# A change to a kernel

A Trainium2 kernel in Tile. Each change is traced through the code before it is run; then its result is given, and at the end why.

## The inputs

From the reference program:

~~~python
D_MODEL = 2048
BATCH = 1
SEQ = 256
DEPTH = 1
MIX_WIDTH = D_MODEL
HEAD_DIM = 128
DSWA_HEADS = (MIX_WIDTH // 2) // HEAD_DIM
DSWA_CONFIGS = ((128, 1), (512, 4), (2048, 16))
ROT_DIM = HEAD_DIM // 4
ROPE_THETA = 500000.0
MLA_HEADS = (MIX_WIDTH // 2) // HEAD_DIM
Q_LORA_RANK = 512
KV_LORA_RANK = 512
QK_NOPE_DIM = 128
QK_ROPE_DIM = 64
V_HEAD_DIM = 128
D_FF = 4 * D_MODEL
Q_BLOCK = 128
NORM_EPS = 1e-6
NEG_INF = -1e30
A_WIDTH = DSWA_HEADS * HEAD_DIM
IN_SPLITS = (A_WIDTH, 2 * A_WIDTH, 3 * A_WIDTH,
             3 * A_WIDTH + Q_LORA_RANK,
             3 * A_WIDTH + Q_LORA_RANK + KV_LORA_RANK)
IN_COLS = 3 * A_WIDTH + Q_LORA_RANK + KV_LORA_RANK + QK_ROPE_DIM
OUT_ROWS = DSWA_HEADS * HEAD_DIM + MLA_HEADS * V_HEAD_DIM
MIX_WIDTH_2 = D_MODEL
ATTN_WIDTH = MIX_WIDTH_2 // 2
ATTN_HEADS = ATTN_WIDTH // HEAD_DIM
KV_HEADS = 2
GQA_GROUP = ATTN_HEADS // KV_HEADS
WINDOW = 128
ATTN_BLOCK = 128
ROPE_THETA_2 = 10000.0
GLA_HEADS = 4
GLA_DECAY_RANK = 16
def setup_inputs(seed=0):
    out = dict(first_inputs(seed))
    for name, value in second_inputs(seed + 1).items():
        if name != "x":
            out[name + "_2"] = value
    return out
def setup_inputs(seed=0):
    import zlib
    import numpy as np
    out = dict(_drawn_inputs(seed))
    spreads = {}
    factors = {'norm1_g_2': 4.58,
     'attn_q_norm_g_2': 8.0,
     'attn_k_norm_g_2': 8.0,
     'attn_sink_2': 8.0,
     'gla_ba_fwd_2': 5.989,
     'gla_ba_bwd_2': 6.583,
     'gla_out_norm_g_2': 8.0,
     'norm2_g_2': 5.801,
     'conv_b_2': 6.298}
    for name, (base, spread) in spreads.items():
        noise = np.random.default_rng([zlib.crc32(name.encode()), seed]).standard_normal(out[name].shape)
        drawn = base * np.exp(spread * noise) if base else spread * noise
        out[name] = __import__('jax').numpy.asarray(drawn.astype(out[name].dtype))
    for name, factor in factors.items():
        out[name] = (out[name] * factor).astype(out[name].dtype)
    return out
~~~

## The kernel

This version passes the check below. Parts that the changes do not touch are left out, as marked.

~~~python
import math
from contextlib import ExitStack
import numpy as np
import concourse.bass as bass
import concourse.tile as tile
from concourse import mybir
from concourse._compat import with_exitstack
F32 = mybir.dt.float32
F32R = mybir.dt.float32r
BF16 = mybir.dt.bfloat16
I32 = mybir.dt.int32
AF = mybir.ActivationFunctionType
ALU = mybir.AluOpType
AX = mybir.AxisListType
PSUM = bass.MemoryType.PSUM
P = 128
T = 256
D = 2048
NC = 16
EPS = 1e-6
NEG = -1e30
G_PRE1, G_CQ, G_CKV, G_PRE2, G_PRE3, G_PRE4, G_BAF, G_BAB, G_CW, G_CB = (
# ... lines 23 to 26 left out
B_WM, B_COS, B_SIN = 0, 512, 768
B_N = 1024
def _constants():
    i = np.arange(P)[:, None]
    j = np.arange(P)[None, :]
    def causal(f):
        return np.concatenate([f(i, j), f(i + P, j), f(i + P, j + P)], axis=1)
# ... lines 34 to 53 left out
    ca = np.concatenate([dmask, cnt, cmask, perm, irow, icol], axis=1).astype(np.float32)
    wm = []
    for tb in range(2):
        rel = np.arange(T)[None, :] - (tb * P + i)
        wm.append(np.where(np.abs(rel) <= 128, 0.0, NEG))
    inv = (1.0 / (10000.0 ** (np.arange(64) / 64.0)).astype(np.float32)).astype(np.float32)
    cos, sin = [], []
    for tb in range(2):
        ang = (np.arange(P) + tb * P).astype(np.float32)[:, None] * inv[None, :]
        ang = ang.astype(np.float32).astype(np.float64)
        cos += [np.cos(ang), np.cos(ang)]
        sin += [-np.sin(ang), np.sin(ang)]
    cb = np.concatenate(wm + cos + sin, axis=1).astype(np.float32)
    same = (i // 64) == (j // 64)
    mf = (same & (i <= j)).astype(np.int32)
# ... lines 69 to 75 stand in the diff
    wraw = ctx.enter_context(tc.tile_pool(name="wraw", bufs=3))
    whl = ctx.enter_context(tc.tile_pool(name="whl", bufs=6))
    big = ctx.enter_context(tc.tile_pool(name="big", bufs=12))
    cst = ctx.enter_context(tc.tile_pool(name="cst", bufs=1))
    scr = ctx.enter_context(tc.tile_pool(name="scr", bufs=2))
    sml = ctx.enter_context(tc.tile_pool(name="sml", bufs=4))
    psb = ctx.enter_context(tc.tile_pool(name="psb", bufs=5, space=PSUM))
    drm = ctx.enter_context(tc.tile_pool(name="drm", bufs=1, space=bass.MemoryType.DRAM))
    pss = ctx.enter_context(tc.tile_pool(name="pss", bufs=3, space=PSUM))
    def slot(shape, dt, name):
        return big.tile(shape, dt, tag="s8", name=name)
    def scratch(shape, name, dt=F32):
        return scr.tile(shape, dt, tag="t2", name=name, bufs=10)
    def junk():
        return scr.tile([P, 512], BF16, tag="junk", name="junk", bufs=2)
    def col(n, name):
        return sml.tile([P, n], F32, tag="col", name=name, bufs=24)
    def bankb(name):
        return psb.tile([P, 512], F32, tag="b", name=name)
    def banks(name):
        return pss.tile([P, 512], F32, tag="s", name=name)
    def mm(ps, lhsT, rhs, start, stop):
        nc.tensor.matmul(ps, lhsT, rhs, start=start, stop=stop, skip_group_check=True)
    def flip(ps, src, start):
        nc.tensor.matmul(ps, src, ident, start=start, stop=True, is_transpose=True, skip_group_check=True)
    def bcast_rows(src, n):
        return bass.AP(tensor=src.tensor, offset=src.offset, ap=[[0, P], [1, n]])
    ident = cst.tile([P, P], F32, tag="ident", name="ident")
    gains = cst.tile([P, G_N], F32, tag="gains", name="gains")
    mhalf = cst.tile([P, 4], F32, tag="mhalf", name="mhalf")
    hpi = cst.tile([P, 1], F32, tag="hpi", name="hpi")
    one = cst.tile([P, 1], F32, tag="one", name="one")
    nc.sync.dma_start(gains[:, :G_PRE2], a["gains"][:, :G_PRE2])
    nc.vector.memset(mhalf, -0.5)
    nc.vector.memset(one, 1.0)
    nc.vector.memset(hpi, math.pi / 2)
# ... lines 112 to 118 stand in the diff
            for i in range(min(WIDTH, len(self.todo))):
                try:
                    next(self.todo[i][1])
# ... lines 122 to 128 stand in the diff
        def flush(self, keys=None):
            while any(keys is None or k in keys for k, _ in self.todo):
                self.step()
    side = Side()
    def split(hi, lo, src):
        nc.scalar.copy(hi, src)
        return nc.vector.tensor_sub(lo, src, hi.bitcast(F32))
    def rstd(ss, n, width):
        v = col(n, "v")
        nc.vector.tensor_scalar(v, ss, 1.0 / width, EPS, op0=ALU.mult, op1=ALU.add)
        r = col(n, "r")
        nc.gpsimd.tensor_tensor(r, v, mhalf[:, :n], op=ALU.pow)
        return r
    def token_sum(ps, parts, start, stop):
        n = len(parts)
        for tb in range(2):
            for i, q in enumerate(parts):
                mm(ps[:, tb:tb + 1], q[:, tb * P:(tb + 1) * P], one, start and tb == 0 and i == 0,
                   stop and i == n - 1)
    def new_T(n, name):
        tiles = [slot([P, 4, 2, T], F32R, f"{name}{j}") for j in range((n + 3) // 4)]
# ... lines 150 to 155 left out
    def spread(r):
        ps = banks("spr")
        for tb in range(2):
            mm(ps[:, tb * P:(tb + 1) * P], r[:, tb:tb + 1].to_broadcast([P, P]), ident, tb == 0, True)
# ... lines 160 to 162 left out
    def scaled_split(hi, lo, src, g):
        nc.scalar.activation(hi, src, AF.Copy, scale=g)
        return nc.vector.scalar_tensor_tensor(lo, src, g, hi.bitcast(F32), op0=ALU.mult, op1=ALU.subtract)
    def w_parts(nk, n, loads, pieces=1, first=False, fold=None):
        raw = wraw.tile([P, nk, n], F32, tag="raw", name="raw")
        q = nk // pieces
        for i in range(pieces):
            if first:
                fetch_xT(i, 1)
            for o, m, src in loads:
                nc.sync.dma_start(raw[:, i * q:(i + 1) * q, o:o + m],
                                  src[i * q * P:(i + 1) * q * P].rearrange("(k p) n -> p k n", p=P))
        h = nk // max(2, pieces)
        for i in range(nk // h):
            if first:
                split_xT(i)
            hi = whl.tile([P, h, n], F32R, tag="hi", name="whi")
            lo = whl.tile([P, h, n], F32R, tag="lo", name="wlo")
            r = raw[:, i * h:(i + 1) * h]
            if fold is None:
                split(hi, lo, r)
# ... lines 184 to 191 stand in the diff
            kk = min(ktile, nk - k0)
            if before is not None:
                before(k0)
            for part in w_parts(kk, *loads_of(ks[k0], kk),
                                pieces=pieces if k0 == 0 else 2 if pieces > 1 and k0 == ktile else 1,
                                first=pieces > 1 and k0 == 0, fold=None if fold is None else fold + k0):
                yield [(k0 + k == 0, k0 + k == nk - 1, *hl(xT, ks[k0 + k]),
                        *([hl2(xT, ks[k0 + k])] if both else []), wh, wl) for k, wh, wl in part]
    def rows_mm(ps, tb, part, n=512):
        s = slice(tb * P, (tb + 1) * P)
        o = ps[tb][:, :n]
        for first, last, xh, xl, wh, wl in part:
            mm(o, xh[:, s], wh, first, False)
            mm(o, xh[:, s], wl, False, False)
            mm(o, xl[:, s], wh, False, last)
    def proj_b(xT, ks, loads_of, evac, n=512, before=None, fold=None):
        ps = [bankb(f"pb{tb}") for tb in range(2)]
        for part in stream(xT, ks, loads_of, before=before, fold=fold):
            for e in part:
                for tb in range(2):
                    rows_mm(ps, tb, [e], n)
        for tb in range(2):
            evac(tb, ps[tb])
    TRAIL = LEAD = 8
    def proj_last(xT, ks, loads_of, evac, done0=None, mid=None, before=None):
        ps = [bankb(f"pb{tb}") for tb in range(2)]
        held, k = [], 0
        for part in stream(xT, ks, loads_of, before=before):
# ... lines 220 to 223 left out
            else:
                rows_mm(ps, 0, part)
                held.append(part)
# ... lines 227 to 230 left out
        for i, part in enumerate(held):
            if i == len(held) - 1 and mid:
# ... lines 233 to 235 left out
    def proj_first(xT, ks, loads_of, flips, evac, n=512, fold=None):
        ps = [bankb(f"pb{tb}") for tb in range(2)]
        parts = stream(xT, ks, loads_of, fold=fold)
        got = [next(parts), next(parts)]
        flips(0, 1)
        rows_mm(ps, 0, got[0], n)
        got.append(next(parts))
        flips(0, 2)
        rows_mm(ps, 0, got[1], n)
        got.append(next(parts))
# ... lines 246 to 260 left out
        for tb in range(2):
            evac(tb, ps[tb])
    def flipper(hT, src_of):
        def flips(tb, j):
            ps = banks("fl")
            src = src_of(tb, j)
            for i in range(4):
                flip(ps[:, i * P:(i + 1) * P], src[:, i * P:(i + 1) * P], i == 0)
            hi = hT[j][:, :, 0, tb * P:(tb + 1) * P]
            lo = hT[j][:, :, 1, tb * P:(tb + 1) * P]
            pv = ps.rearrange("p (c t) -> p c t", t=P)
            split(hi, lo, pv)
        return flips
    def col4(j):
        return slice(j * 512, (j + 1) * 512)
    def mean_of(ss, n, pre, extra=None):
        t = col(1, "mt")
        nc.vector.reduce_sum(t, ss[:, :n], axis=AX.X)
        if extra is None:
            nc.vector.tensor_scalar(pre, t, 1.0 / D, EPS, op0=ALU.mult, op1=ALU.add)
        else:
            nc.vector.scalar_tensor_tensor(pre, t, 1.0 / D, extra, op0=ALU.mult, op1=ALU.add)
    def last_rstd(ss, pre):
        v = col(1, "lv")
        nc.vector.scalar_tensor_tensor(v, ss, 1.0 / D, pre, op0=ALU.mult, op1=ALU.add)
        r = col(1, "lr")
        nc.gpsimd.tensor_tensor(r, v, mhalf[:, :1], op=ALU.pow)
        return r
    def sum_squares(src, res):
        ss = col(2, "ssq")
        for tb in range(2):
            s4 = col(4, "ss4")
            for j in range(4):
                nc.scalar.activation(junk(), src[tb][:, col4(j)], AF.Square, accum_out=s4[:, j:j + 1])
                yield
            nc.vector.reduce_sum(ss[:, tb:tb + 1], s4, axis=AX.X)
            yield
        res.append(rstd(ss, 2, D))
    def proj_a(xT, ks, loads_of, evac, n=512, ktile=4, before=None, pieces=1, fold=None):
        ps = [bankb(f"pa{b}") for b in range(n // 256)]
        def body(part):
            for m in range(n // P):
                o = ps[m // 2][:, (m % 2) * T:(m % 2) * T + T]
                c = slice(m * P, (m + 1) * P)
                for first, last, xh, xl, wh, wl in part:
                    mm(o, wh[:, c], xh, first and m % 2 == 0, False)
                    mm(o, wh[:, c], xl, False, False)
                    mm(o, wl[:, c], xh, False, last)
        for part in stream(xT, ks, loads_of, ktile, before, pieces, fold=fold):
            body(part)
        evac(ps)
    turn = [0]
    def proj_m(xT, ks, loads_of, evac, fold=None):
        turn[0] ^= 1
        ps = [banks(f"pm{b}") if turn[0] and b < 3 else bankb(f"pm{b}") for b in range(4)]
# ... lines 316 to 324 left out
    def cols_of(w, c0, n=512):
        return lambda k, kk: (n, [(0, n, w[k * P:(k + kk) * P, c0:c0 + n])])
    def evac_hl(dst, c, ps):
        hi, lo = hl(dst, c)
        nc.scalar.copy(hi, ps)
        nc.vector.tensor_sub(lo, ps, hi.bitcast(F32))
    hT = new_T(NC, "hT")
    xT = [slot([P, 8, T], F32, f"xT{j}") for j in range(2)]
    def chunk(tiles, c, n=1):
# ... lines 334 to 364 left out
        ps = banks("st")
# ... lines 366 to 381 left out
        for tb in range(2):
# ... lines 383 to 411 left out
        nc.scalar.activation(cos_t, ang, AF.Sin, bias=hpi, scale=-1.0)
# ... lines 413 to 420 left out
    def latent(c0, g0, name, **kw):
        dst = new_T(4, name)
        rs = []
        def evac(ps):
            sq = [scratch([P, 2, T], "lsq") for _ in range(2)]
            for c in range(4):
                src = ps[c // 2][:, (c % 2) * T:(c % 2) * T + T]
# ... lines 428 to 447 left out
    side.rate = 1
# ... lines 449 to 455 left out
        ps = banks("rp")
# ... lines 457 to 465 left out
    raw = wraw.tile([P, NC, 64], F32, tag="raw", name="raw")
    nc.sync.dma_start(raw, w_in[:, 4096:4160].rearrange("(k p) n -> p k n", p=P))
    ps = bankb("kr")
    for i in range(2):
        hi = whl.tile([P, 8, P], F32R, tag="hi", name="whi")
        lo = whl.tile([P, 8, P], F32R, tag="lo", name="wlo")
# ... lines 472 to 490 left out
    for pr in range(4):
        raw = wraw.tile([P, 4, 2, 192], F32, tag="raw", name="raw")
        nc.sync.dma_start(raw.rearrange("p k h n -> p k (h n)"),
                          a["w_uq"][:, pr * 384:(pr + 1) * 384].rearrange("(k p) n -> p k n", p=P))
        ps = [bankb("uq0"), bankb("uq1")]
        for i in range(2):
            hi = whl.tile([P, 2, 384], F32R, tag="hi", name="whi")
            lo = whl.tile([P, 2, 384], F32R, tag="lo", name="wlo")
# ... lines 499 to 520 left out
    mixes = {}
    def mix_for(chunk):
        j = chunk // 4
        if j not in mixes:
            mixes[j] = new_T(4, f"mix{j}_")
        return mixes[j]
    def attend(qT, kT, extra, v_of, scale, mask, cnt, chunk):
        ps = banks("sc")
        for i, (o, q0, nk) in enumerate(((0, 0, P), (P, P, T))):
# ... lines 530 to 540 left out
        nm = col(2, "nm")
        sm = col(2, "sm")
        rs = col(2, "rs")
# ... lines 544 to 548 left out
        for i, r in enumerate(rng):
            if cnt is None:
                nc.scalar.activation(e[:, r], s[:, r], AF.Exp, bias=nm[:, i:i + 1], accum_out=sm[:, i:i + 1])
            else:
                nc.scalar.activation(e[:, r], s[:, r], AF.Exp, bias=nm[:, i:i + 1])
                nc.vector.scalar_tensor_tensor(e[:, r], e[:, r], 1.0, cnt[:, r], op0=ALU.mult, op1=ALU.mult,
                                               accum_out=sm[:, i:i + 1])
# ... lines 556 to 560 left out
        pt = banks("pt")
# ... lines 562 to 565 left out
        pT = scratch([P, 384], "pT")
        nc.scalar.copy(pT, pt[:, :384])
        yield
        po = banks("po")
# ... lines 570 to 579 left out
    side.rate = RATE1
    for pr in range(4):
# ... lines 582 to 601 left out
        for tb in range(2):
            nc.scalar.activation(vb[:, tb, pr * 256:(pr + 1) * 256], pv[:, tb * T:(tb + 1) * T], AF.Copy,
                                 scale=rkv[:, tb:tb + 1])
# ... lines 605 to 608 left out
        nc.scalar.activation(dst, ps, AF.Copy, scale=r1[0][:, tb:tb + 1])
# ... lines 610 to 619 left out
    def heads_T(nat, nh, dst_of):
        for h0 in range(0, nh, 2):
            ps = banks("hT")
            for h in range(2):
                for tb in range(2):
                    flip(ps[:, h * T + tb * P:h * T + (tb + 1) * P],
                         nat[tb][:, (h0 + h) * P:(h0 + h + 1) * P], h == 0 and tb == 0)
            nc.scalar.copy(dst_of(h0), ps.rearrange("p (h t) -> p h t", t=T))
    for nm in ("q", "k"):
        qkT[nm] = slot([P, 8, T], F32, f"a_{nm}T")
    def proj_qk(nm, c0, blk):
        nat = {}
# ... lines 632 to 636 left out
    for blk in range(2):
# ... lines 638 to 644 left out
    for blk in range(2):
        proj_b(hT, range(NC), cols_of(w_in, 2048 + blk * 512),
               lambda tb, ps: nc.scalar.activation(va[:, tb, blk * 512:(blk + 1) * 512], ps, AF.Copy,
                                                   scale=r1[0][:, tb:tb + 1]))
        for h in range(4):
            side.add(4 * blk + h, dswa(4 * blk + h))
    xN = [slot([P, D], F32, f"xn{tb}") for tb in range(2)]
    gp = slot([P, D], F32, "gp1")
    nc.sync.dma_start(gp, bcast_rows(a["norm_attn_post"], D))
    for tb in range(2):
        nc.sync.dma_start(xN[tb], a["x"][tb * P:(tb + 1) * P, :])
    yg = [slot([P, D], F32, f"yg{tb}") for tb in range(2)]
    MK = [8, 9, 10, 11, 12, 13, 14, 15, 0, 1, 2, 3, 4, 5, 6, 7]
    mix = [None] * 4
    def need(k0):
        side.flush(MK[k0:k0 + 4])
        for j in mixes:
            mix[j] = mixes[j][0]
    def bank3(ps):
        return ps.rearrange("p (m t) -> p m t", t=T)
    class Post:
        def __init__(self, xN, yg, ss, pre):
            self.xN, self.yg, self.ss, self.pre = xN, yg, ss, pre
        def chain(self, tb):
            r = last_rstd(self.ss[tb][:, 3:4], self.pre[tb])
            for j in range(4):
                x = self.xN[tb][:, col4(j)]
                nc.vector.scalar_tensor_tensor(x, self.yg[tb][:, col4(j)], r, x, op0=ALU.mult, op1=ALU.add)
        def src(self, tb, j):
            return self.xN[tb][:, col4(j)]
    def sums():
        return [col(4, f"ss{tb}") for tb in range(2)], [col(1, f"pre{tb}") for tb in range(2)]
    ss, pre = sums()
    hT = new_T(NC, "hT")
    post = Post(xN, yg, ss, pre)
    flips = flipper(hT, post.src)
    for g in range(4):
        def evac(tb, ps):
            nc.scalar.activation(junk(), ps, AF.Square, accum_out=ss[tb][:, g:g + 1])
# ... lines 684 to 686 left out
        if g < 3:
            proj_b(mix, MK, cols_of(a["w_out"], g * 512), evac, before=need)
        else:
            proj_last(mix, MK, cols_of(a["w_out"], g * 512), evac, lambda: post.chain(0), lambda: flips(0, 0))
            post.chain(1)
    r2 = []
    acc = [slot([P, D], F32, f"acc{tb}") for tb in range(2)]
    SB = 16
    ss, pre = sums()
    for sb in range(64 // SB):
        end = sb == 64 // SB - 1
        if sb == 1:
            side.flush()
            e4 = col(2, "e4")
            nc.vector.tensor_mul(e4, r2[0], r2[0])
            nc.vector.tensor_mul(e4, e4, e4)
            nc.vector.reciprocal(e4, e4)
            nc.vector.tensor_scalar(e4, e4, EPS, None, op0=ALU.mult)
        if end:
            gp = slot([P, D], F32, "gp2")
            nc.sync.dma_start(gp, bcast_rows(a["norm_mlp_post"], D))
        u = new_T(SB, "u")
        for g in range(SB // 4):
            def evac(m, main, cross):
                uf = scratch([P, T], "uf")
                t = scratch([P, T], "rl")
                nc.scalar.copy(t, cross)
                nc.vector.tensor_add(t, main, t)
                nc.vector.scalar_tensor_tensor(uf, t, 0.0, t, op0=ALU.max, op1=ALU.mult)
                split(*hl(u, 4 * g + m), uf)
            cols = cols_of(a["w_up"], (sb * SB + g * 4) * P)
            if sb == 0 and g == 0:
                uN = {}
                def evac_rows(tb, ps):
                    t = scratch([P, 512], "rl")
                    uN[tb] = scratch([P, 512], "un")
                    nc.scalar.activation(t, ps, AF.Relu)
                    nc.vector.scalar_tensor_tensor(uN[tb], ps, 0.0, t, op0=ALU.max, op1=ALU.mult)
# ... lines 725 to 729 left out
                proj_first(hT, range(NC), cols, flips, evac_rows, fold=G_PRE2)
                side.rate = 1
                side.add("r2", sum_squares(xN, r2))
                side.add("u", flip_rows())
            else:
                proj_m(hT, range(NC), cols, evac, fold=G_PRE2)
        if sb == 0:
            side.flush(["u"])
        if end:
            hT = new_T(NC, "hT")
            post = Post(xN, acc, ss, pre)
            flips = flipper(hT, post.src)
        for g in range(4):
            def evac(tb, ps):
                o = acc[tb][:, col4(g)]
                if sb == 0:
                    nc.scalar.copy(o, ps)
                    return
                nc.vector.tensor_add(o, ps, o)
                if end:
                    nc.scalar.activation(junk(), o, AF.Square, accum_out=ss[tb][:, g:g + 1])
# ... lines 751 to 753 left out
            cols = lambda k, kk: (512, [(0, 512, a["w_down"][(sb * SB + k) * P:(sb * SB + k + kk) * P, col4(g)])])
# ... lines 755 to 757 left out
            else:
                proj_b(u, range(SB), cols, evac)
    r3 = []
    cb_t = cst.tile([P, B_N], F32, tag="cc", name="cb_t")
    nc.sync.dma_start(cb_t, a["cb"])
    cm_t = cst.tile([P, 2 * P], I32, tag="cm", name="cm_t")
    nc.sync.dma_start(cm_t, a["cm"])
    rows = cst.tile([P, 128 + 128 + 256 + 8], F32, tag="rows", name="rows")
    gq, gk, go, snk = rows[:, 0:128], rows[:, 128:256], rows[:, 256:512], rows[:, 512:520]
    for dst, nm, n in ((gq, "attn_q_norm_g_2", 128), (gk, "attn_k_norm_g_2", 128),
                       (go, "gla_out_norm_g_2", 256), (snk, "attn_sink_2", 8)):
        nc.sync.dma_start(dst, bcast_rows(a[nm], n))
    misc = slot([P, 2, 4, T], F32, "misc")
    wa2 = misc[0:32, 1].rearrange("p (d h) t -> p d (h t)", d=2)
    nc.vector.memset(misc[0:32, 1], 0.0)
    nc.sync.dma_start(wa2[0:16, 0, :], a["gla_wa2_fwd_2"])
    nc.sync.dma_start(wa2[16:32, 1, :], a["gla_wa2_bwd_2"])
    def swapped(t):
        v = t.rearrange("p (a b) -> p a b", b=64)
        return v[:, ::-1, :]
    rts = cst.tile([P, 2, 2, 2, P], F32, tag="rot", name="rts")
    rt = {}
    for i, (nm, g) in enumerate((("q", gq), ("k", gk))):
        rt[nm] = rts[:, i]
        for tb in range(2):
            nc.vector.tensor_mul(rt[nm][:, 0, tb, :], cb_t[:, B_COS + tb * P:B_COS + (tb + 1) * P], g)
            nc.vector.tensor_mul(rt[nm][:, 1, tb, :].rearrange("p (a b) -> p a b", b=64),
                                 cb_t[:, B_SIN + tb * P:B_SIN + (tb + 1) * P].rearrange("p (a b) -> p a b", b=64),
                                 swapped(g))
    w_in2 = a["w_in_2"]
    vg = slot([P, 2, 1024], F32, "vg")
    x2 = drm.tile([T, D], F32, name="x2")
    vg0 = {}
    proj_first(hT, range(NC), cols_of(w_in2, 2560), flips, vg0.__setitem__, fold=G_PRE3)
    side.rate = 1
    side.add("r3", sum_squares(xN, r3))
    for tb in range(2):
        nc.sync.dma_start(x2[tb * P:(tb + 1) * P, :], xN[tb])
    side.flush(["r3"])
    r3q = col(2, "r3q")
    nc.vector.scalar_tensor_tensor(r3q, r3[0], 1.0 / P, r3[0], op0=ALU.mult, op1=ALU.mult)
    r3row = scratch([P, T], "r3row")
    nc.scalar.copy(r3row, spread(r3[0]))
    r3 = [r3[0][:, tb:tb + 1] for tb in range(2)]
    for tb in range(2):
        nc.scalar.activation(vg[:, tb, 0:512], vg0[tb], AF.Copy, scale=r3[tb])
    def norm_rope(nm, tb, src, nh, dst):
        n = nh * P
        sq = scratch([P, 512], "sq")
        nc.scalar.activation(sq[:, :n], src, AF.Square)
        ss = col(4, "hss")
# ... lines 809 to 833 stand in the diff
        for b in range(2):
            nc.vector.scalar_tensor_tensor(qkg[:, 0, 2 * b:2 * b + 2, :], bank3(ps[b]), P ** -0.5,
                                           r3row.unsqueeze(1).to_broadcast([P, 2, T]), op0=ALU.mult, op1=ALU.mult)
    def kg_evac(ps):
        for b in range(2):
            nc.vector.tensor_mul(qkg[:, 1, 2 * b:2 * b + 2, :], bank3(ps[b]),
                                 r3row.unsqueeze(1).to_broadcast([P, 2, T]))
    kv = slot([P, 8, T], F32, "kv2")
    kaT = kv[:, 0:2, :]
    vw = kv[:, 2:4, :]
    lrN = kv[:, 4, 0:64].rearrange("p (b n) -> p b n", b=2)
    lrT = kv[0:32, 5, :]
    kan = {tb: scratch([P, 512], "kan") for tb in range(2)}
    pst = [bankb("ka0"), bankb("ka1"), bankb("kb0"), bankb("kb1")]
    for k0 in range(0, NC, 4):
        rows_ = slice(k0 * P, (k0 + 4) * P)
        for half, loads in enumerate(([(0, 272, w_in2[rows_, 1024:1296])],
                                      [(0, 240, w_in2[rows_, 1296:1536]), (240, 32, w_in2[rows_, 4608:4640])])):
            for part in w_parts(4, 272, loads, fold=G_PRE3 + k0):
                es = [(k0 + k == 0, k0 + k == NC - 1, *hl(hT, k0 + k), wh, wl) for k, wh, wl in part]
                for e in es:
                    for tb in range(2):
                        rows_mm(pst[2 * half:2 * half + 2], tb, [e], 272)
    for tb in range(2):
        for dst, src in ((lrN[:, tb, :], pst[2 + tb][:, 240:272]), (vw[:, tb, 16:256], pst[2 + tb][:, 0:240]),
                         (vw[:, tb, 0:16], pst[tb][:, 256:272])):
            nc.scalar.activation(dst, src, AF.Copy, scale=r3[tb])
# ... lines 861 to 867 stand in the diff
    side.add("k", k_heads())
    zz = slot([P, 4, 2, T], F32, "zz")
    az = slot([P, 4, 2, T], F32, "az")
    def decay():
        ps = banks("lrT")
# ... lines 873 to 879 stand in the diff
                mm(ps[:, d * T:(d + 1) * T], wa2[:, d, h * P:(h + 1) * P], lrT, d == 0, True)
# ... lines 881 to 904 stand in the diff
    nc.vector.memset(sm64[:, 0, 0:T:64], 0.0)
    nc.vector.memset(sm64[:, 1, 63:T:64], 0.0)
    nc.vector.memset(sm64[:, 2, 0:T:128], 0.0)
    nc.vector.memset(sm64[:, 3, 127:T:128], 0.0)
    att = slot([P, 4, 512], F32, "att")
# ... lines 910 to 926 stand in the diff
            nc.vector.tensor_sub(ad[:, d, :].rearrange("p (c i) -> p c i", i=64), bv,
# ... lines 928 to 942 stand in the diff
            bv = b.rearrange("p d (c e i) -> p d c e i", e=2, i=n)
# ... lines 944 to 1041 stand in the diff
            o = sg[:, tb, blk * 512:(blk + 1) * 512]
            nc.scalar.activation(o, ps, AF.Silu, scale=r3[tb])
            o = o.rearrange("p (h e) -> p h e", e=T)
# ... lines 1045 to 1088 stand in the diff
        for j in mixes:
            mix[j] = mixes[j][0]
    ss, pre = sums()
    hT = new_T(NC, "hT")
    z = {}
    def chain4(tb):
        r = last_rstd(ss[tb][:, 3:4], pre[tb])
        for j in range(4):
            z[tb, j] = scratch([P, 512], "z")
            nc.vector.tensor_scalar(z[tb, j], xN[tb][:, col4(j)], r, None, op0=ALU.mult)
    flips = flipper(hT, lambda tb, j: z[tb, j])
    for g in range(4):
        def evac(tb, ps):
            o = xN[tb][:, col4(g)]
            nc.vector.tensor_add(o, ps, o)
            nc.scalar.activation(junk(), o, AF.Square, accum_out=ss[tb][:, g:g + 1])
            if g == 2:
                mean_of(ss[tb], 3, pre[tb])
# ... lines 1107 to 1113 stand in the diff
    def conv(ps, cc, dst):
        w = [gains[:, G_CW + i * 88 + cc:G_CW + i * 88 + cc + 1] for i in range(3)]
        b = gains[:, G_CB + cc:G_CB + cc + 1]
        nc.scalar.activation(dst, ps, AF.Identity, bias=b, scale=w[1])
        nc.vector.scalar_tensor_tensor(dst[:, 1:T], ps[:, 0:T - 1], w[0], dst[:, 1:T], op0=ALU.mult, op1=ALU.add)
        nc.vector.scalar_tensor_tensor(dst[:, 0:T - 1], ps[:, 1:T], w[2], dst[:, 0:T - 1], op0=ALU.mult, op1=ALU.add)
    c0 = 0
    for sbn in (16, 16, 12):
        u = new_T(sbn, "u2")
        last = c0 + sbn == 44
        for g in range(sbn // 2):
            gv = {}
            f0 = (c0 + 2 * g) * P
            def loads(k, kk):
                r = slice(k * P, (k + kk) * P)
                return 512, [(0, T, a["w_up_2"][r, f0:f0 + T]), (T, T, a["w_up_2"][r, DF + f0:DF + f0 + T])]
            def gate(m, main, u=u, gv=gv, g=g, c0=c0):
                val, c = m // 2, m % 2
                if c == 0:
                    gv[val] = scratch([P, 512], "gv")
# ... lines 1134 to 1141 left out
                hi = u[g // 2][:, 2 * (g % 2):2 * (g % 2) + 2, 0, :]
                lo = u[g // 2][:, 2 * (g % 2):2 * (g % 2) + 2, 1, :]
                split(hi, lo, t.rearrange("p (m t) -> p m t", t=T))
            def evac(m, main, cross):
                us = scratch([P, T], "us")
                nc.scalar.copy(us, cross)
                nc.vector.tensor_add(us, main, us)
                gate(m, us)
            if c0 + g == 0:
                uN = {}
                def evac_rows(tb, ps):
                    uN[tb] = scratch([P, 512], "un")
                    nc.scalar.copy(uN[tb], ps)
                def flip_rows(gate=gate):
                    for b in range(2):
                        ps = banks("fu")
                        for m in range(2):
                            for tb in range(2):
                                flip(ps[:, m * T + tb * P:m * T + (tb + 1) * P],
# ... lines 1161 to 1165 left out
                proj_first(hT, range(NC), loads, flips, evac_rows, fold=G_PRE4)
                side.rate = 1
                side.add("u", flip_rows())
            else:
                proj_m(hT, range(NC), loads, evac, fold=G_PRE4)
        side.flush()
        for g in range(4):
            def evac(tb, ps):
                o = xN[tb][:, col4(g)]
                for i in range(2 if last and g == 3 else 1):
                    n = 256 if last and g == 3 else 512
                    s = slice(i * n, (i + 1) * n)
# ... lines 1178 to 1183 left out
            else:
                proj_b(u, range(sbn), cols, evac)
# ... lines 1186 to 1192 left out
def kernel(**inputs):
    import concourse.bacc as _bacc
    import concourse.tile as _tile
    from concourse.bass_utils import run_bass_kernel_spmd as _run
# ... lines 1197 to 1202 left out
    arrays["gains"] = np.ascontiguousarray(np.concatenate(
        [np.asarray(inputs[name])[0].reshape(-1, P).T for name in _COLS], axis=1))
# ... lines 1205 to 1211 left out
    out = nc.dram_tensor("out_0", (T, D), F32, kind="ExternalOutput").ap()
# ... lines 1213 to 1216 left out
~~~

## The check

Each version is built for the chip and then run in the instruction-level simulator with its race detector on. The run must end, and the outputs must be finite and agree with the reference within bounds. A version can fail by a data race, a semaphore race, a deadlock, NaN or inf, wrong values, a read of memory that it has not written, or a refusal by the build. The simulator fills memory that was never written with NaN and refuses most reads of bytes that still belong to an earlier tile. Tile gives a tile its slot at its first write; tiles of one tag take their slots in the order in which the code first writes them, while other ready work may be reordered; a deadlock over slots is found when the kernel is built.

## Change 1, to the kernel above

~~~diff
--- before.py
+++ after.py
@@ -69,7 +69,7 @@
     mb = (same & (i > j)).astype(np.int32)
     cm = np.concatenate([mf, mb], axis=1).astype(np.int32)
     return np.eye(P, dtype=np.float32), ca, cb, cm
-WIDTH, RATE1, RATE2 = 2, 2, 2
+WIDTH, RATE1, HOLD = 2, 2, 100.0
 @with_exitstack
 def tile_two_blocks(ctx: ExitStack, tc: tile.TileContext, a: dict, out: bass.AP):
     nc = tc.nc
@@ -112,7 +112,7 @@
     nc.scalar.activation(junk()[:, :1], one, AF.Square)
     class Side:
         def __init__(self):
-            self.todo, self.rate = [], 0
+            self.todo, self.rate, self.pay, self.credit = [], 0, 0.0, 0.0
         def add(self, key, gen):
             self.todo.append((key, gen))
         def step(self):
@@ -122,7 +122,28 @@
                 except StopIteration:
                     del self.todo[i]
                     return
+        def spend(self):
+            self.credit = min(self.credit + self.pay, 2 * self.pay)
+            held = []
+            while self.credit > 0:
+                free = [t for t in self.todo[:WIDTH] if t not in held]
+                if not free:
+                    return
+                try:
+                    cost = next(free[0][1]) or 0.0
+                except StopIteration:
+                    self.todo.remove(free[0])
+                    continue
+                if cost >= HOLD:
+                    cost -= HOLD
+                    held.append(free[0])
+                elif len(free) > 1:
+                    self.todo[:2] = self.todo[1::-1]
+                self.credit -= cost
         def tick(self):
+            if self.pay:
+                self.spend()
+                return
             for _ in range(self.rate):
                 if self.todo:
                     self.step()
@@ -184,8 +205,10 @@
             else:
                 for k in range(h):
                     scaled_split(hi[:, k], lo[:, k], r[:, k], gain(fold + i * h + k))
-            yield [(i * h + k, hi[:, k], lo[:, k]) for k in range(h)]
-            side.tick()
+            step = 1 if side.pay else h
+            for k0 in range(0, h, step):
+                yield [(i * h + k, hi[:, k], lo[:, k]) for k in range(k0, k0 + step)]
+                side.tick()
     def stream(xT, ks, loads_of, ktile=4, before=None, pieces=1, both=False, fold=None):
         nk = len(ks)
         for k0 in range(0, nk, ktile):
@@ -809,25 +832,25 @@
         nc.vector.reduce_sum(ss[:, :nh], sq[:, :n].rearrange("p (h d) -> p h d", d=P), axis=AX.X)
         v = col(nh, "hv")
         nc.vector.tensor_scalar(v, ss[:, :nh], r3q[:, tb:tb + 1], EPS, op0=ALU.mult, op1=ALU.add)
-        yield
+        yield 0.8 * nh / 4 + HOLD
         r = col(nh, "hr")
         nc.gpsimd.tensor_tensor(r, v, mhalf[:, :nh], op=ALU.pow)
         nc.vector.tensor_scalar(r, r, r3[tb], None, op0=ALU.mult)
-        yield
+        yield 0.2
         t = scratch([P, 512], "nr_t")
         t4 = t[:, :n].rearrange("p (h d) -> p h d", d=P)
         nc.vector.tensor_mul(t4, src.rearrange("p (h d) -> p h d", d=P),
                              r.unsqueeze(2).to_broadcast([P, nh, P]))
-        yield
+        yield 0.15 * nh
         d4 = dst.rearrange("p (h d) -> p h d", d=P)
         nc.vector.tensor_mul(d4, t4, rt[nm][:, 0, tb, :].unsqueeze(1).to_broadcast([P, nh, P]))
-        yield
+        yield 0.15 * nh
         b = scratch([P, 512], "nr_b")
         b4 = b[:, :n].rearrange("p (h d) -> p h d", d=P)
         for hf in range(2):
             nc.vector.tensor_mul(b4[:, :, hf * 64:(hf + 1) * 64], t4[:, :, (1 - hf) * 64:(2 - hf) * 64],
                                  rt[nm][:, 1, tb, hf * 64:(hf + 1) * 64].unsqueeze(1).to_broadcast([P, nh, 64]))
-        yield
+        yield 0.18 * nh
         nc.vector.tensor_add(dst, dst, b[:, :n])
     qkg = slot([P, 2, 4, T], F32, "qkg")
     def qg_evac(ps):
@@ -861,7 +884,7 @@
     def k_heads():
         for tb in range(2):
             yield from norm_rope("k", tb, pst[tb][:, :256], 2, kan[tb][:, :256])
-            yield
+            yield 0.3 + HOLD
         heads_T(kan, 2, lambda h0: kaT)
         ready.append("k")
     ready = []
@@ -873,7 +896,7 @@
         for tb in range(2):
             mm(ps[:32, tb * P:(tb + 1) * P], lrN[:, tb, :], ident, tb == 0, True)
         nc.scalar.copy(lrT, ps[:32, :T])
-        yield
+        yield HOLD
         for h in range(4):
             ps = banks("z")
             for d in range(2):
@@ -881,24 +904,85 @@
             for d, g0 in ((0, G_BAF), (1, G_BAB)):
                 ba = gains[:, g0 + h:g0 + h + 1]
                 nc.scalar.activation(az[:, h, d, :], ps[:, d * T:(d + 1) * T], AF.Abs, bias=ba)
-                yield
+                yield 0.4
                 nc.vector.tensor_scalar(zz[:, h, d, :], ps[:, d * T:(d + 1) * T], ba, 0.0, op0=ALU.add, op1=ALU.min)
         azf = az.rearrange("p h d t -> p (h d t)")
         zzf = zz.rearrange("p h d t -> p (h d t)")
-        yield
+        yield HOLD
         pieces = [slice(i * 512, (i + 1) * 512) for i in range(4)]
         for s in pieces:
             ins = nc.scalar.activation(azf[:, s], azf[:, s], AF.Exp, scale=-1.0)
-            yield
+            yield 0.2
         for s in pieces:
             with tc.issue_after(ins.ins):
                 nc.scalar.activation(azf[:, s], azf[:, s], AF.Ln, bias=one)
-            yield
+            yield 0.6
             nc.vector.tensor_sub(zzf[:, s], zzf[:, s], azf[:, s])
         ready.append("z")
-    side.rate = RATE2
+    side.pay = 0.7
     side.add("z", decay())
     proj_a(hT, range(NC), cols_of(w_in2, 1536), qg_evac, fold=G_PRE3)
+    qaT = slot([P, 8, T], F32, "qaT")
+    mixes.clear()
+    def window(h):
+        g = h // 4
+        while f"q{g}" not in ready or "k" not in ready:
+            yield HOLD
+        ps = banks("wsc")
+        for tb in range(2):
+            mm(ps[:, tb * T:(tb + 1) * T], qaT[:, h, tb * P:(tb + 1) * P], kaT[:, g, :], tb == 0, True)
+        s = scratch([P, 512], "ws")
+        nc.vector.scalar_tensor_tensor(s, ps, P ** -0.5, cb_t[:, B_WM:B_WM + 512], op0=ALU.mult, op1=ALU.add)
+        yield 0.7
+        m = col(2, "wm")
+        nc.vector.reduce_max(m, s.rearrange("p (b n) -> p b n", b=2), axis=AX.X)
+        nm = col(2, "wnm")
+        nc.vector.tensor_scalar(nm, m, snk[:, h:h + 1], -1.0, op0=ALU.max, op1=ALU.mult)
+        yield 0.7
+        e = scratch([P, 512], "we")
+        sm = col(2, "wsm")
+        es = col(2, "wes")
+        nc.scalar.activation(es, nm, AF.Exp, bias=snk[:, h:h + 1])
+        for tb in range(2):
+            r = slice(tb * T, (tb + 1) * T)
+            nc.scalar.activation(e[:, r], s[:, r], AF.Exp, bias=nm[:, tb:tb + 1], accum_out=sm[:, tb:tb + 1])
+        yield 0.3
+        rs = col(2, "wrs")
+        nc.vector.tensor_add(sm, sm, es)
+        nc.vector.reciprocal(rs, sm)
+        for tb in range(2):
+            r = slice(tb * T, (tb + 1) * T)
+            nc.vector.tensor_scalar(e[:, r], e[:, r], rs[:, tb:tb + 1], None, op0=ALU.mult)
+        yield 0.8 + HOLD
+        pt = banks("wpt")
+        for sb in range(2):
+            for tb in range(2):
+                flip(pt[:, sb * T + tb * P:sb * T + (tb + 1) * P],
+                     e[:, tb * T + sb * P:tb * T + (sb + 1) * P], sb == 0 and tb == 0)
+        yield HOLD
+        pT = scratch([P, 512], "wpT")
+        nc.scalar.copy(pT, pt)
+        yield HOLD
+        po = banks("wpo")
+        for sb in range(2):
+            mm(po[:, :T], vw[:, sb, g * P:(g + 1) * P], pT[:, sb * T:(sb + 1) * T], sb == 0, sb == 1)
+        yield HOLD
+        evac_hl(mix_for(h), h % 4, po[:, :T])
+    def q_block(blk):
+        def q_heads(blk, src):
+            nat = {}
+            for tb in range(2):
+                nat[tb] = scratch([P, 512], "nat")
+                yield from norm_rope("q", tb, src[tb], 4, nat[tb])
+                yield 0.6 + HOLD
+            heads_T(nat, 4, lambda h0: qaT[:, blk * 4 + h0:blk * 4 + h0 + 2, :])
+            ready.append(f"q{blk}")
+        src = {}
+        proj_b(hT, range(NC), cols_of(w_in2, blk * 512), src.__setitem__, fold=G_PRE3)
+        side.add(f"q{blk}", q_heads(blk, src))
+        for h in range(4):
+            side.add(4 * blk + h, window(4 * blk + h))
+    q_block(0)
     proj_a(hT, range(NC), cols_of(w_in2, 2048), kg_evac, fold=G_PRE3)
     sm64 = misc[:, 0]
     nc.vector.memset(sm64, 1.0)
@@ -910,17 +994,17 @@
     IG = 1.0 / 16.0
     def gla(h):
         while "z" not in ready:
-            yield
+            yield HOLD
         tmp = [slot([P, 4, 2, T], F32, f"gt{j}") for j in range(2)]
         b6 = tmp[0][:, 0]
         b12 = tmp[0][:, 1]
         for i, b in enumerate((b6, b12)):
-            yield
+            yield 1.2 * i
             nc.vector.tensor_tensor_scan(b[:, 0, :], sm64[:, 2 * i, :], zz[:, h, 0, :], 0.0,
                                          op0=ALU.mult, op1=ALU.add)
             nc.vector.tensor_tensor_scan(b[:, 1, ::-1], sm64[:, 2 * i + 1, ::-1], zz[:, h, 1, ::-1], 0.0,
                                          op0=ALU.mult, op1=ALU.add)
-        yield
+        yield 1.2
         ad = tmp[0][:, 2]
         for d, rf in ((0, 32), (1, 31)):
             bv = b6[:, d, :].rearrange("p (c i) -> p c i", i=64)
@@ -928,15 +1012,15 @@
                                  bv[:, :, rf:rf + 1].to_broadcast([P, 4, 64]))
         qd = ad
         kd = tmp[0][:, 3]
-        yield
+        yield 0.8
         nc.scalar.activation(kd, ad, AF.Exp, scale=-IG)
         nc.scalar.activation(qd, ad, AF.Exp, scale=IG)
-        yield
+        yield 0.2
         qv = qkg[:, 0, h, :].unsqueeze(1).to_broadcast([P, 2, T])
         kv_ = qkg[:, 1, h, :].unsqueeze(1).to_broadcast([P, 2, T])
         nc.vector.tensor_mul(qd, qd, qv)
         nc.vector.tensor_mul(kd, kd, kv_)
-        yield
+        yield 1.2
         qi = tmp[1][:, 0]
         ki = tmp[1][:, 1]
         for i, (b, n) in enumerate(((b6, 64), (b12, 128))):
@@ -944,98 +1028,41 @@
             qv_ = qi[:, i, :].rearrange("p (c e i) -> p c e i", e=2, i=n)
             kv2 = ki[:, i, :].rearrange("p (c e i) -> p c e i", e=2, i=n)
             c = T // (2 * n)
-            yield
+            yield 0.4 * i
             nc.scalar.activation(qv_[:, :, 0, :], bv[:, 1, :, 0, :], AF.Exp, scale=IG)
             nc.scalar.activation(qv_[:, :, 1, :], bv[:, 0, :, 1, :], AF.Exp, scale=IG)
             nc.vector.tensor_sub(kv2[:, :, 0, :], bv[:, 0, :, 0, n - 1:n].to_broadcast([P, c, n]), bv[:, 0, :, 0, :])
             nc.vector.tensor_sub(kv2[:, :, 1, :], bv[:, 1, :, 1, 0:1].to_broadcast([P, c, n]), bv[:, 1, :, 1, :])
-        yield
+        yield 0.4
         nc.scalar.activation(ki, ki, AF.Exp, scale=IG)
         nc.vector.tensor_mul(qi, qi, qv)
-        yield
+        yield 0.6
         nc.vector.tensor_mul(ki, ki, kv_)
+        yield 0.6 + HOLD
         pd, px = banks("pd"), banks("px")
         for d in range(2):
             for b in range(2):
                 s = slice(b * P, (b + 1) * P)
                 mm(pd[:, d * T + b * P:d * T + (b + 1) * P], kd[:, d, s], qd[:, d, s], d == 0 and b == 0, True)
-        yield
+        yield HOLD
         lo_, hi_ = slice(0, P), slice(P, T)
         mm(px[:, 0:128], ki[:, 0, lo_], qi[:, 0, lo_], True, True)
         mm(px[:, 128:256], ki[:, 1, lo_], qi[:, 1, hi_], False, True)
         mm(px[:, 256:384], ki[:, 1, hi_], qi[:, 1, lo_], False, True)
         mm(px[:, 384:512], ki[:, 0, hi_], qi[:, 0, hi_], False, True)
-        yield
+        yield HOLD
         nc.scalar.copy(att[:, h, :], px)
         at_h = att[:, h, :]
-        yield
+        yield HOLD
         for d in range(2):
             for b in range(2):
-                yield
+                yield 0.2
                 o = at_h[:, b * 384:b * 384 + P]
                 nc.vector.copy_predicated(o, cm_t[:, d * P:(d + 1) * P], pd[:, d * T + b * P:d * T + (b + 1) * P])
+        ready.append(f"g{h}")
     for h in range(4):
         side.add(f"g{h}", gla(h))
-    qaT = slot([P, 8, T], F32, "qaT")
-    mixes.clear()
-    def window(h):
-        g = h // 4
-        while f"q{g}" not in ready or "k" not in ready:
-            yield
-        ps = banks("wsc")
-        for tb in range(2):
-            mm(ps[:, tb * T:(tb + 1) * T], qaT[:, h, tb * P:(tb + 1) * P], kaT[:, g, :], tb == 0, True)
-        s = scratch([P, 512], "ws")
-        nc.vector.scalar_tensor_tensor(s, ps, P ** -0.5, cb_t[:, B_WM:B_WM + 512], op0=ALU.mult, op1=ALU.add)
-        yield
-        m = col(2, "wm")
-        nc.vector.reduce_max(m, s.rearrange("p (b n) -> p b n", b=2), axis=AX.X)
-        nm = col(2, "wnm")
-        nc.vector.tensor_scalar(nm, m, snk[:, h:h + 1], -1.0, op0=ALU.max, op1=ALU.mult)
-        yield
-        e = scratch([P, 512], "we")
-        sm = col(2, "wsm")
-        es = col(2, "wes")
-        nc.scalar.activation(es, nm, AF.Exp, bias=snk[:, h:h + 1])
-        for tb in range(2):
-            r = slice(tb * T, (tb + 1) * T)
-            nc.scalar.activation(e[:, r], s[:, r], AF.Exp, bias=nm[:, tb:tb + 1], accum_out=sm[:, tb:tb + 1])
-        yield
-        rs = col(2, "wrs")
-        nc.vector.tensor_add(sm, sm, es)
-        nc.vector.reciprocal(rs, sm)
-        for tb in range(2):
-            r = slice(tb * T, (tb + 1) * T)
-            nc.vector.tensor_scalar(e[:, r], e[:, r], rs[:, tb:tb + 1], None, op0=ALU.mult)
-        yield
-        pt = banks("wpt")
-        for sb in range(2):
-            for tb in range(2):
-                flip(pt[:, sb * T + tb * P:sb * T + (tb + 1) * P],
-                     e[:, tb * T + sb * P:tb * T + (sb + 1) * P], sb == 0 and tb == 0)
-        yield
-        pT = scratch([P, 512], "wpT")
-        nc.scalar.copy(pT, pt)
-        yield
-        po = banks("wpo")
-        for sb in range(2):
-            mm(po[:, :T], vw[:, sb, g * P:(g + 1) * P], pT[:, sb * T:(sb + 1) * T], sb == 0, sb == 1)
-        yield
-        evac_hl(mix_for(h), h % 4, po[:, :T])
-    for blk in range(2):
-        def q_heads(blk, src):
-            nat = {}
-            for tb in range(2):
-                nat[tb] = scratch([P, 512], "nat")
-                yield from norm_rope("q", tb, src[tb], 4, nat[tb])
-                yield
-            heads_T(nat, 4, lambda h0: qaT[:, blk * 4 + h0:blk * 4 + h0 + 2, :])
-            ready.append(f"q{blk}")
-        src = {}
-        proj_b(hT, range(NC), cols_of(w_in2, blk * 512), src.__setitem__, fold=G_PRE3)
-        side.add(f"q{blk}", q_heads(blk, src))
-        for h in range(4):
-            side.add(4 * blk + h, window(4 * blk + h))
+    q_block(1)
     sg = slot([P, 2, 1024], F32, "sg")
     for blk in range(2):
         def evac(tb, ps):
@@ -1045,44 +1072,43 @@
             nc.vector.tensor_mul(o, o, go.unsqueeze(1).to_broadcast([P, 2, T]))
         proj_b(hT, range(NC), cols_of(w_in2, 3584 + blk * 512), evac, fold=G_PRE3)
     def gla_out(h):
+        while f"g{h}" not in ready:
+            yield HOLD
         po = banks("gpo")
         for tb in range(2):
             for sb in range(2):
                 mm(po[:, tb * T:(tb + 1) * T], att[:, h, sb * T + tb * P:sb * T + (tb + 1) * P],
                    vg[:, sb, h * 256:(h + 1) * 256], tb == 0 and sb == 0, sb == 1)
-        yield
+        yield HOLD
         ss = col(2, "gss")
         for tb in range(2):
             nc.scalar.activation(junk()[:, :T], po[:, tb * T:(tb + 1) * T], AF.Square, accum_out=ss[:, tb:tb + 1])
-        yield
+        yield 0.2
         r = rstd(ss, 2, T)
-        yield
+        yield 0.2
         og = scratch([P, 2, T], "og")
         for tb in range(2):
             nc.vector.scalar_tensor_tensor(og[:, tb, :], po[:, tb * T:(tb + 1) * T], r[:, tb:tb + 1],
                                            sg[:, tb, h * 256:(h + 1) * 256], op0=ALU.mult, op1=ALU.mult)
-        yield
+        yield 1.0 + HOLD
         ps = banks("ogT")
         for c in range(2):
             for tb in range(2):
                 flip(ps[:, c * T + tb * P:c * T + (tb + 1) * P], og[:, tb, c * P:(c + 1) * P],
                      c == 0 and tb == 0)
-        yield
+        yield HOLD
         mt = mix_for(8 + 2 * h)[0]
         c0 = 2 * (h % 2)
         pv = ps.rearrange("p (c t) -> p c t", t=T)
         nc.scalar.copy(mt[:, c0:c0 + 2, 0, :], pv)
         nc.vector.tensor_sub(mt[:, c0:c0 + 2, 1, :], pv, mt[:, c0:c0 + 2, 0, :].bitcast(F32))
+    proj_b(hT, range(NC), cols_of(w_in2, 3072),
+           lambda tb, ps: nc.scalar.activation(vg[:, tb, 512:1024], ps, AF.Copy, scale=r3[tb]), fold=G_PRE3)
+    for h in range(4):
+        side.add(8 + h, gla_out(h))
     xN = [slot([P, D], F32, f"xm{tb}") for tb in range(2)]
     for tb in range(2):
         nc.sync.dma_start(xN[tb], x2[tb * P:(tb + 1) * P, :])
-    side.flush([f"g{h}" for h in range(4)])
-    for h in range(2):
-        side.add(8 + h, gla_out(h))
-    proj_b(hT, range(NC), cols_of(w_in2, 3072),
-           lambda tb, ps: nc.scalar.activation(vg[:, tb, 512:1024], ps, AF.Copy, scale=r3[tb]), fold=G_PRE3)
-    for h in range(2, 4):
-        side.add(8 + h, gla_out(h))
     MK = list(range(NC))
     def need(k0):
         side.flush([k for k in MK[k0:k0 + 4] if k < 8] + [8 + (k - 8) // 2 for k in MK[k0:k0 + 4] if k >= 8])
@@ -1107,7 +1133,7 @@
         if g < 3:
             proj_b(mix, MK, cols_of(a["w_out_2"], g * 512), evac, before=need)
         else:
-            side.rate = 0
+            side.rate, side.pay = 0, 0.0
             proj_last(mix, MK, cols_of(a["w_out_2"], g * 512), evac, lambda: chain4(0), lambda: flips(0, 0))
             chain4(1)
     DF = 5632
~~~

### Trace

1. The diff, hunk by hunk.
- `RATE2` goes and `HOLD` comes. `Side` gains `pay`, `credit` and `spend`.
- `w_parts` yields one k at a time while `pay` is set, so there are more ticks.
- `norm_rope`, `k_heads` and `decay` yield costs; their tiles are unchanged.
- `qaT` (tag s8), `window` and a new `q_block` move up. `q_block(0)` now runs before the kg projection.
- `gla` yields costs and appends `g{h}` to `ready`.
- `q_block(1)` runs after the four `gla` generators are queued.
- `gla_out` waits for `g{h}`. The 3072 projection moves before the `xm` tiles, and `side.flush([g0..g3])` is removed.
- The end sets `side.pay` to 0.

2. Can `spend` spin or lose a generator? `cost = next(free[0][1]) or 0.0` accepts a bare yield. A waiting `yield HOLD` puts the entry in `held`, so `free` empties and the loop returns. `self.todo[1::-1]` on two or more entries is [1, 0], a plain swap. A zero cost still advances its generator, so every loop ends.

3. Can `flush` spin, since `step` reaches only two entries? The queue order is k, z, q0, w0..w3, g0..g3, q1, w4..w7, 8..11. Each waits only on earlier entries: w0 on q0 and k, `gla` on z, w4 on q1, `gla_out(h)` on g{h}. Swaps stay within the first pair, so the oldest unfinished work is always in reach. No Python hang.

4. Names and data. `g{h}` is appended after the last `copy_predicated` into `att`, which covers the removed flush. `need` flushes keys 0..7 and 8 + (k-8)//2, and the generators carry those keys. `side.add(f"q{blk}")` binds `src` per call. `kaT`, `vw` and `snk` are written by code that precedes the windows. `vg` columns 512:1024 are now written before any `gla_out` is queued, so heads 2 and 3 read written data. Values look sound.

5. PSUM tag "s", 3 slots. Only two generators are active at once. Two `gla` heads may order pd0, pd1, px0, px1. px1 waits for px0, which `nc.scalar.copy(att[:, h, :], px)` frees, provided `att` has a slot. Tag "b" has 5 slots: `src` of q1 holds 2 until `norm_rope` reads it, leaving 3 for each projection pair. This closes only if the evacuations can run.

6. Legality of the one-k yield. `rows_mm` and `proj_a` take lists of any length, and the first and last flags come from k0 + k. In `proj_first`, `next(parts)` is no longer called while `pay` is set, since `pay` is zeroed before its next use in the last projections. Closed.

7. Tag s8: `bufs=12`, each tile 8 KiB. Which tiles live across this phase?
- `hT`: 4 tiles, read by every projection up to 3072.
- `misc` (`sm64`): 1, read by the scans of all four heads.
- `vg`: 1, read by `gla_out`.
- `kv2` (`kaT`, `vw`): 1, read by w0..w7.
- `qkg` and `zz`: 2, read by all four heads.
That is 9. `az` dies when `decay` ends.

8. What is first written next, in the new order? Each projection gives 16 ticks of 0.7, about 11 units. k and z cost about 10 and nearly fill the 1536 projection. q0 costs about 7 and is queued after its own projection, so it and the first windows run in the kg projection. q0 ends with `heads_T(nat, 4, ...)`, which writes `qaT`: 10. Each window costs 2.5, and w0 ends with `evac_hl(mix_for(h), ...)`, which writes mix0: 11. Only then does a `gla` enter the first two entries, because w0..w3 stand ahead of g0..g3; g0 can start beside the last window, after w0 is done.

9. Now g0. The first scan writes `gt0` of head 0: 12. The next tiles are `gt1` of head 0 or `gt0` of head 1. Either is a thirteenth tile. What could free a slot?
- `gt0` of head 0: read by the `bv` operands of the lines that write `qi` in `gt1`, so it cannot die before `gt1` has a slot.
- `misc`, `qkg`, `zz`: read by heads 1 to 3, whose tiles come later in the tag.
- `kv2`, `qaT`: read by w4..w7, queued behind the `gla` heads, and their path to `mix1` also needs a later slot.
- mix0: read by the `w_out_2` projection.
- `vg`: read by `gla_out`, which needs `att`.
- `hT`: freed only after the 3072 matmuls.

10. Could 3072 run ahead of the blocked tiles and free `hT`? The two `sg` projections come first. Their evacuation writes `sg`, also tag s8 and first written after the early `gla` tiles. With `sg` stuck, sg0 holds 2 PSUM slots and sg1 holds 2, leaving 1 of 5. `proj_b` needs two for 3072 and alternates tb0 and tb1. So `hT` cannot be finished, and the cycle closes.

11. Check this tally against the passing order. There `qaT` and mix0 come after the `gla` heads. The first pair fits: 9, two `gt0`, one `gt1` make 12, and `gt0` of head 0 then dies. In the second pair, `att` plus two `gt0` make 12 and `gt1` of head 2 would be a thirteenth. The passing kernel builds, so the tally may be strict by one tile there; the printed lines do not show why. The new order is therefore tested with a margin.

12. With that margin: in the new order `hT` 4, `misc`, `vg`, `kv2`, `qkg`, `zz`, `qaT`, mix0 and `att` already make 12 with no `gt` tile. About 30 units of `gla` work span the `sg` projections, so `sg` makes 13 and a running head's pair makes 15. The old order had `misc`, `qkg` and `zz` nearly dead by then. The excess is three tiles, beyond any one-tile slack in step 11.

13. Remaining places. `xm` after 3072 only eases pressure. Tag "t2" has 10 slots, and `gv` or `z` come later. No unordered access was found, since Tile orders all of these.

14. Ranking. Race and value suspicions closed. The slot cycle on tag s8 does not depend on run-time timing, because the order of first writes is fixed by the code; it would be met at build. The forecast is a deadlock over slots, with doubt left by the count in step 11.

Verdict before the run: it deadlocks (chance of passing: 21 in 100).

### Result

The version deadlocked.

~~~text
DeadlockException: Deadlock detected!
Tile gt0_10829 (needed by I-10851, InstTensorScalarPtr from kernel.py::1003) is waiting for a slot of tag 's8' of pool 'big' (bufs=12); all of that tag's slots are held by gt0_10782, hT0_8563, hT1_8564, hT2_8565, hT3_8566, kv2_9444, misc_9189, mix0_0_10651, qaT_10101, qkg_9443, vg_9202, zz_9765.
Tile pb1_11295 (needed by I-11307, InstMatmult from kernel.py::98) is waiting for a slot of tag 'b' of pool 'psb' (bufs=5); all of that tag's slots are held by pb0_10860, pb0_11082, pb0_11294, pb1_10861, pb1_11083.
Tile whi_11464 (needed by I-11466, InstActivation from kernel.py::185) is waiting for a slot of tag 'hi' of pool 'whl' (bufs=6); all of that tag's slots are held by whi_11298, whi_11336, whi_11363, whi_11385, whi_11414, whi_11440.
Tile raw_11779 (needed by I-11780, InstDMACopy from kernel.py::194) is waiting for a slot of tag 'raw' (without tag= or offset=, a tile's tag is its name) of pool 'wraw' (bufs=3); all of that tag's slots are held by raw_11462, raw_11546, raw_11696.
If the tiles on a line above must be live at the same time, raise bufs= for their tag or give some of them another tag.
  line 1239, in kernel: with _tile.TileContext(nc) as tc:
~~~

## Trying a fix

Steps 8 and 9 found it: gt0_10829 is head 1's gt0, the thirteenth s8 tile; qaT_10101 and mix0_0_10651 stand ahead because q_block(0) precedes the gla generators. Only that order is at fault: q_block(0) must follow them; paced spending stays.

~~~diff
--- before.py
+++ after.py
@@ -983,5 +983,4 @@
         for h in range(4):
             side.add(4 * blk + h, window(4 * blk + h))
-    q_block(0)
     proj_a(hT, range(NC), cols_of(w_in2, 2048), kg_evac, fold=G_PRE3)
     sm64 = misc[:, 0]
@@ -1063,4 +1062,5 @@
     for h in range(4):
         side.add(f"g{h}", gla(h))
+    q_block(0)
     q_block(1)
     sg = slot([P, 2, 1024], F32, "sg")
~~~

Nine s8 tiles then precede the heads. Two gt0 and one gt1 make twelve, and pd frees the next. For heads 2 and 3, misc and zz die after the last scans, which pays for att. The risk is tag b: q0 and q1 sources hold four of five banks when sg starts, but norm_rope needs no s8 tile and can free them. Slower pacing leaves some doubt about later first writes. Chance of passing: 83 in 100.

The patched version passed the check.

The run confirms that moving `q_block(0)` suffices; the patched version was not run on a chip. It cures the fault and keeps paced spending, but gives up the q0 work and windows under the kg projection. "`q_block(0)` must follow them" is too strong: fewer or shorter-lived tiles could also do. The pass does not show the forecast's slot counts or bank order. The code shows no other place to mend.

## Why change 1 failed

Tile gives a slot at the first write, and within a tag those writes keep the code's order. A short-lived tile therefore waits if long-lived ones of its tag are written ahead of it and all of that tag's slots are held, and none can leave when each one's last read stands behind that wait. Before the change the four `gla` heads were queued ahead of both q blocks, so `qaT` and mix0 took slots only after the early `gt` tiles.

On a chip. The build stops while the instructions are being ordered, so no program exists and nothing reaches a chip.

The trace in hindsight. Steps 8 to 10 decided it: `qaT`, mix0 and the first `gt0` fill 10, 11 and 12, and the result bears out the PSUM count, "leaving 1 of 5".

Step 11 is false: "`gt1` of head 2 would be a thirteenth". In the old lockstep order heads 2 and 3 have both run their scans by then, the last reads of `misc` and `zz`, so 12 drops to 10 and that `gt1` is the eleventh. No one-tile slack is needed.

Step 12 is false in "The excess is three tiles": `att` is first written after `gt1`, so it held nothing, and the build stopped one tile over. The patched version keeps both q blocks behind the heads, and its pass agrees with this recount.

Step 8's costs recount: 10.12 for k and z, 7.04 for q0, 2.5 per window. The doubt left from step 11 is settled.

To carry over. When a change moves the first write of a long-lived tile ahead of short-lived tiles of the same tag, list the holders at each later first write in the new order, with each one's last read. Check whether that last read itself waits on a slot later in the tag or on a PSUM bank whose evacuation does.
